# A change to a kernel

A Trainium2 kernel in raw Bass. Each change is traced through the code before it is run; then its result is given, and at the end why.

## The inputs

From the reference program:

~~~python
D_MODEL = 1024
BATCH = 1
SEQ = 1024
DEPTH = 2
GRID_W = 64
EPS = 1e-6
A_HEADS = 8
A_HEAD_DIM = D_MODEL // 16
A_WIDTH = A_HEADS * A_HEAD_DIM
CONV_WIDTH = 3
B_GROUPS = 4
B_GROUP_DIM = D_MODEL // 8
B_WIDTH = B_GROUPS * B_GROUP_DIM
EVEN_IN = 4 * A_WIDTH + 2 * B_WIDTH
EVEN_MIX = A_WIDTH + B_WIDTH
HEAD_DIM = 128
N_HEADS = D_MODEL // HEAD_DIM
N_KV_HEADS = N_HEADS // 4
Q_WIDTH = N_HEADS * HEAD_DIM
KV_WIDTH = N_KV_HEADS * HEAD_DIM
ODD_IN = 2 * Q_WIDTH + 2 * KV_WIDTH
ROPE_THETA = 10000.0
Q_BLOCK = 128
N_EVEN = (DEPTH + 1) // 2
N_ODD = DEPTH // 2
DEPTH_2 = 1
D_MIX = 2 * D_MODEL
D_POOL = D_MIX // 2
D_MLSTM = D_MIX - D_POOL
POOL_WINDOWS = (2, 4, 8, 16)
N_POOL_GROUPS = len(POOL_WINDOWS)
POOL_GROUP_DIM = D_POOL // N_POOL_GROUPS
N_HEADS_2 = 4
HEAD_DIM_2 = D_MLSTM // N_HEADS_2
QKV_BLOCK = 4
N_QKV_BLOCKS = D_MLSTM // QKV_BLOCK
CONV_WIDTH_2 = 5
CHUNK = 128
N_DIRS = 2
NEG_INF = -1e30
_drawn_inputs = setup_inputs
def setup_inputs(seed=0):
    out = dict(first_inputs(seed))
    for name, value in second_inputs(seed + 1).items():
        if name != "x":
            out[name + "_2"] = value
    return out
def setup_inputs(seed=0):
    import zlib
    import numpy as np
    out = dict(_drawn_inputs(seed))
    spreads = {}
    factors = {'norm_odd': 8.0, 'q_gain': 8.0, 'k_gain': 8.0, 'conv_b_2': 4.996}
    for name, (base, spread) in spreads.items():
        noise = np.random.default_rng([zlib.crc32(name.encode()), seed]).standard_normal(out[name].shape)
        drawn = base * np.exp(spread * noise) if base else spread * noise
        out[name] = __import__('jax').numpy.asarray(drawn.astype(out[name].dtype))
    for name, factor in factors.items():
        out[name] = (out[name] * factor).astype(out[name].dtype)
    return out
~~~

## The kernel

This version passes the check below. Parts that the changes do not touch are left out, as marked.

~~~python
from contextlib import ExitStack
import numpy as np
import concourse.bass as bass
from concourse import mybir
P = 128
S = 1024
D = 1024
KT = D // P
HALF = 512
EPS = 1e-6
F32 = mybir.dt.float32
F32R = mybir.dt.float32r
# ... lines 13 to 17 left out
HEADS, KV_HEADS = 8, 2
GROUP = HEADS // KV_HEADS
QT = S // P
# ... lines 21 to 31 left out
BASE = np.cumsum([0, EVEN_IN, EVEN_OUT, ODD_IN, ODD_OUT, SEC_IN, SEC_OUT]).tolist()
# ... lines 33 to 46 left out
    def link(instruction, semaphore=None):
# ... lines 48 to 55 left out
def build(nc, x_t, weight_units, channel_params, ident_in, dft_d, dft_s, rope, edge, block_mask,
          qkv_blocks, gate_w, gate_b, pool_w, reset_mask, out):
    ctx = ExitStack()
    with ctx:
        def sem(name):
            return ctx.enter_context(nc.semaphore(name))
# ... lines 62 to 92 left out
        w_hi = keep("w_hi", [P, 2, KT * P], F32R)
        w_lo = keep("w_lo", [P, 2, KT * P], F32R)
# ... lines 95 to 100 left out
        opb_hi = keep("opb_hi", [P, KT, S], F32R)
        opb_lo = keep("opb_lo", [P, KT, S], F32R)
# ... lines 103 to 127 left out
        pt_b_lo = nc.alloc_sbuf_tensor_at("pt_b_lo", [P, QT, 2 * P], F32R, offset=at[0])
        v_all = keep("v_all", [P, KV_HEADS, 2, QT, P], F32R)
        v_hi, v_lo = v_all[:, :, 0, :, :], v_all[:, :, 1, :, :]
        pt_hi = keep("pt_hi", [P, QT, 2 * P], F32R)
        pt_lo = keep("pt_lo", [P, QT, 2 * P], F32R)
# ... lines 133 to 140 left out
        pt_b_hi = nc.alloc_sbuf_tensor_at("pt_b_hi", [P, QT, 2 * P], F32R, offset=at[0])
        k_all = keep("k_all", [P, KV_HEADS, 2, S], F32R)
# ... lines 143 to 231 left out
        pair = [ctx.enter_context(nc.psum_tensor(f"pair{i}", [P, S], F32)) for i in range(2)]
        aux = ctx.enter_context(nc.psum_tensor("aux", [P, 4 * HALF], F32))
# ... lines 234 to 238 left out
        w_split = sem("w_split")
# ... lines 240 to 243 left out
        unit_done = sem("unit_done")
        pair_free = [sem(f"pair_free{i}") for i in range(2)]
# ... lines 246 to 262 left out
        q_scaled, z_scaled = sem("q_scaled"), sem("z_scaled")
        raw_ready = sem("raw_ready")
        qhi_ready, q_ready = sem("qhi_ready"), sem("q_ready")
        bg_done, bg_free = sem("bg_done"), sem("bg_free")
        vt_ready, vtr_done, vhi_ready, v_ready = sem("vt_ready"), sem("vtr_done"), sem("vhi_ready"), sem("v_ready")
        szq_ready, s_done, neg_ready, exp_done = sem("szq_ready"), sem("s_done"), sem("neg_ready"), sem("exp_done")
        p_ready, t_done, pt_hi_ready, pt_ready = sem("p_ready"), sem("t_done"), sem("pt_hi_ready"), sem("pt_ready")
        pv_done, yq_done = sem("pv_done"), sem("yq_done")
# ... lines 271 to 286 left out
        ab_done = sem("ab_done")
        cq_ready, gr_loaded = sem("cq_ready"), [sem(f"gr_loaded{i}") for i in range(2)]
        kw_ready, upd_done, state_ready, acp_ready, h_done = (
            sem("kw_ready"), sem("upd_done"), sem("state_ready"), sem("acp_ready"), sem("h_done"))
        ht_read = sem("ht_read")
        bn_ready, rh_ready, ln_done, ht_done = sem("bn_ready"), sem("rh_ready"), sem("ln_done"), sem("ht_done")
        bd_made, m_done, shift_ready, skip_ready = (
            sem("bd_made"), sem("m_done"), sem("shift_ready"), sem("skip_ready"))
        mz_in = [sem(f"mz_in{i}") for i in range(2)]
        out_made, out_stored = sem("out_made"), [sem(f"out_stored{i}") for i in range(2)]
        def last_unit(job):
            return job if job < BASE[5] else BASE[5] + Y3_UNITS.index((job - BASE[5], 1))
        def wait_job(eng, job):
            eng.wait_ge(unit_done, last_unit(job) + 1)
        OP0 = {"even": 0, "y1": KT, "odd": 2 * KT, "y2": 3 * KT, "in": 4 * KT, "y3": 5 * KT}
        UNIT0 = {"even": BASE[0], "y1": BASE[1], "odd": BASE[2], "y2": BASE[3], "in": BASE[4], "y3": BASE[5]}
        Y0 = {"y1": 0, "y2": KT, "y3": 2 * KT}
        Y_DRAM = {"y1": y1_dram, "y2": y2_dram, "y3": y3_dram}
        THROUGH = {"y1": KT - 2, "y2": KT - 1, "y3": 2 * KT - 2}
        STORED = {"y1": (0, 0), "y2": (3, 3), "y3": (7, 6)}
        def stored(layer, n):
            return 16 * (STORED[layer][n % 2] + n // 2 + 1)
        def back(layer, k):
            before = {"y1": 0, "y2": int(k < THROUGH["y1"]),
                      "y3": int(k % KT < THROUGH["y1"]) + int(k % KT < THROUGH["y2"])}[layer]
            return 16 * (before + k // KT + 1)
        def out_buffer(h):
            return out_e if h < LAST else out_last
# ... lines 315 to 329 stand in the diff
            if h >= 1 or n in (0, 2):
                return aux[:, 0:S]
            return pair[0][:, :] if n == 5 else aux[:, S:2 * S]
        PREP_FROM = 1
        SCORES_AT = {7: (0, 8)}
        WEIGH_AT = (8, 9)
        LAST = MH - 1
        DECAY_AT = [{3: (0, 3), 4: (3, 6), 5: (6, 8), 6: (8, 11), 7: (11, 14), 8: (14, 16)}] + \
            [{1: (0, 4), 2: (4, 8), 3: (8, 12), 4: (12, 16)}] * LAST
        SPREAD = {(0, 0): (0,), (0, 1): (1, 2), (0, 2): (3, 4), (0, 3): (5, 6), (0, 4): (7,)}
        OWN = {(1, 10): (3,), (1, 11): (4,), (1, 13): (2,), (1, 14): (5,),
               (0, 0): (1,), (0, 1): (6,), (0, 2): (0,), (0, 3): (7,)}
        AT_END = {(1, 9): (4,), (1, 10): (3,), (1, 11): (5,)}
        STATS_AT = [SPREAD] * (LAST - 1) + [OWN, AT_END]
        FACTOR_AT = [5] * LAST + [4]
        SHIFT_AT = [6] * LAST + [5]
        LN_AT = [{6: (0, 1), 7: (2, 3, 4), 8: (5, 6), 9: (7,)}] * LAST + \
            [{6: (0, 1), 7: (2, 3), 8: (4, 5), 9: (6, 7)}]
        SKIP_AT = [(10, 12)] * LAST + [(10, 11)]
        TURN_AT = [(11, 14)] * LAST + [(11, 13)]
        GAIN_AT = [(12, 15)] * LAST + [(12, 14)]
        EARLY_HI = {0: 0, 1: 1, 12: 2, 13: 3}
        def sums_before(h, n, d):
            return NDIR * CH * h + NDIR * n + d
        ROWS_AT = 2
        block = ctx.enter_context(nc.Block())
        @block.sync
        def _(sp):
            loaded = [0]
            def weights_to(n):
                for u in range(loaded[0], min(n, UNITS)):
                    if u >= 3:
                        sp.wait_ge(w_split, u - 2)
# ... lines 363 to 382 left out
            for k in range(4, KT):
                sp.dma_start(xa[:, k, :], x_t[k]).then_inc(x_loaded[k], 16)
            weights_to(3)
            sp.dma_start(ident[:, :], ident_in).then_inc(consts, 16)
            sp.dma_start(tab_d[:, :, :], dft_d).then_inc(tables_in, 16)
            sp.dma_start(tab_s[:, :, :, :], dft_s).then_inc(tables_in, 16)
            for j in range(AB):
                weights_to(6 * j + 9)
                store_y("y1", 2 * j, y_a)
                store_y("y1", 2 * j + 1, y_a)
                if j == 2:
                    sp.wait_ge(rstd_ready, 1)
                    for k in range(THROUGH["y1"]):
                        sp.wait_ge(y_stored[k % 2], stored("y1", k))
                        sp.dma_start(y1_in[k], y1_dram[k]).then_inc(y_in[k], 16)
            weights_to(BASE[2] + 3)
            for k in range(KT):
                sp.wait_ge(x_done, k + 1)
                sp.dma_start(x1_dram[k], xa[:, k, :]).then_inc(x_stored, 16)
            sp.wait_ge(unit_done, BASE[2])
            sp.dma_start(rope_sb[:, :, :], rope).then_inc(rope_in, 16)
            for h in range(HEADS):
                weights_to(min(BASE[2] + 11 + 2 * h, BASE[3] + 3))
                store_y("y2", h, y_b)
                if h == HEADS - 2:
                    sp.wait_ge(unit_done, BASE[3])
                    for k in range(THROUGH["y2"]):
                        load_y("y2", k, opb_raw, KT)
                    sp.wait_ge(s_done, QT * HEADS)
                    for k in (0, 1, 2, 3, 6, 7, 4, 5):
                        if k == 4:
                            sp.wait_ge(pv_done, 4 * HEADS - 1)
                        sp.dma_start(xc[:, k, :], x1_dram[k]).then_inc(x_loaded[k], 16)
            weights_to(BASE[3] + 4)
            sp.wait_ge(op_ready, OP0["y2"] + KT)
            sp.dma_start(blocks_d[:, :, :, :], qkv_blocks[1]).then_inc(consts_d, 16)
            sp.dma_start(bmask_d[:, :], block_mask).then_inc(consts_d, 16)
            sp.dma_start(gw_sb[:, :, :], gate_w).then_inc(consts_d, 16)
            sp.dma_start(gb_sb[:, :], gate_b).then_inc(consts_d, 16)
            sp.dma_start(edge_sb[:, :, :, :], edge).then_inc(consts_d, 16)
            for k in range(KT):
                weights_to(BASE[3] + 5 + k)
                sp.wait_ge(x_done, KT + k + 1)
                sp.dma_start(x2_dram[k], xc[:, k, :]).then_inc(x_stored, 16)
            sp.wait_ge(rstd_ready, 4)
            sp.dma_start(r_dram, rstd_c[:, :]).then_inc(r_stored, 16)
            for g in range(2):
                sp.dma_start(pw_sb[:, g, :, :], pool_w[g]).then_inc(pw_loaded[g], 16)
            for g in range(4):
                weights_to(BASE[4] + 15 + 4 * g)
                store_y("y3", 2 * g, y_d)
                store_y("y3", 2 * g + 1, y_d)
                if g + 2 < 4:
                    sp.dma_start(pw_sb[:, g % 2, :, :], pool_w[g + 2]).then_inc(pw_loaded[g % 2], 16)
                if g == 2:
                    sp.wait_ge(gate_ready, 1)
                    sp.dma_start(gate_dram[:, :], gate_rows[:, :]).then_inc(gate_stored, 16)
            def load_bm(h):
                if h >= 1:
                    sp.wait_ge(wt_made, NDIR * h)
                for d in range(NDIR):
                    sp.dma_start(bm_b[:, d, :], bm_dram[MH * d + h:MH * d + h + 1, :]
                                 .broadcast_to([P, S])).then_inc(bm_loaded, 16)
# ... lines 446 to 457 left out
            for t in range(KT):
# ... lines 459 to 461 left out
                if t == ROWS_AT:
# ... lines 463 to 468 left out
                    for d in range(NDIR):
                        for n, row in enumerate((a_row, t_row, f_row, b_row)):
# ... lines 471 to 487 left out
            sp.wait_ge(unit_done, BASE[5])
            sp.wait_ge(mz_stored[0], 16 * KT // 2)
            sp.wait_ge(mz_stored[1], 16 * KT // 2)
            def load_rows(h, half):
                if h >= 1:
                    sp.wait_ge(cq_ready, NDIR * ((CH - 1) * (h - 1) + (CH // 2 - 1 if half == 0 else CH - 1)))
                for d in range(NDIR):
                    cols = slice(0, HALF) if half == d else slice(HALF, S)
# ... lines 496 to 536 left out
            for k in range(KT):
                if k < 6:
                    sp.wait_ge(op_ready, OP0["y3"] + KT + k + 1)
                elif k == 6:
# ... lines 541 to 545 left out
            for half in range(2):
                cols = slice(half * HALF, (half + 1) * HALF)
# ... lines 548 to 553 left out
        def _(pool):
            def split(u):
                pool.wait_ge(w_loaded[u % 3], 16 * (u // 3 + 1))
                if u >= 2:
                    pool.wait_ge(unit_done, u - 1)
                    pool.wait_ge(w_split, u - 1)
                pool.tensor_copy(w_hi[:, u % 2, :], w_raw[:, u % 3, :]).then_inc(w_hi_done, 1)
                pool.wait_ge(w_hi_done, u + 1)
                pool.tensor_tensor(w_lo[:, u % 2, :], w_raw[:, u % 3, :], w_hi[:, u % 2, :],
                                   ALU.subtract).then_inc(w_split, 1)
            def split_begin(u):
                pool.wait_ge(w_first[u], 16)
                pool.tensor_copy(w_hi[:, u, 0:HALF], w_raw[:, u, 0:HALF]).then_inc(w_half, 1)
                pool.wait_ge(w_half, 2 * u + 1)
                pool.tensor_tensor(w_lo[:, u, 0:HALF], w_raw[:, u, 0:HALF], w_hi[:, u, 0:HALF],
                                   ALU.subtract).then_inc(w_half, 1)
            def split_rest(u):
                pool.wait_ge(w_loaded[u], 16)
                pool.tensor_copy(w_hi[:, u, HALF:S], w_raw[:, u, HALF:S]).then_inc(w_hi_done, 1)
                pool.wait_ge(w_hi_done, u + 1)
                pool.tensor_tensor(w_lo[:, u, HALF:S], w_raw[:, u, HALF:S], w_hi[:, u, HALF:S],
                                   ALU.subtract).then_inc(w_split, 1)
# ... lines 576 to 590 left out
            def scaled(h, n, d):
                c = n if d == 0 else CH - 1 - n
                cols = slice(c * P, (c + 1) * P)
# ... lines 594 to 598 left out
                elif h >= 1:
# ... lines 600 to 616 left out
        def _(pe):
            def unit(u, job, hi, lo, layer, kt0=0, wait_operand=False, first=True, last=True, slots=None, read=None):
                pe.wait_ge(w_split, u + 1)
                if first and job >= 2:
                    pe.wait_ge(pair_free[bank(job)], job // 2)
# ... lines 622 to 627 left out
                mm.then_inc(unit_done, 1)
            def unit_tile(u, job, hi, lo, k, kt0=0, first=True, last=True, slots=None):
                acc = pair[bank(job)]
                khi = slots[kt0 + k] if slots else kt0 + k
                wh = w_hi[:, u % 2, k * P:(k + 1) * P]
                wl = w_lo[:, u % 2, k * P:(k + 1) * P]
                for n, (w, x, kx) in enumerate(((wh, hi, khi), (wh, lo, kt0 + k), (wl, hi, khi))):
                    for half in range(2):
                        cols = slice(half * HALF, (half + 1) * HALF)
# ... lines 637 to 640 left out
            def high_products(u, k, hi, slot, acc=None, first=True):
                acc = pair[bank(u)] if acc is None else acc
                for w in (w_hi, w_lo):
                    for half in range(2):
                        cols = slice(half * HALF, (half + 1) * HALF)
                        pe.matmul(acc[:, cols], w[:, u % 2, k * P:(k + 1) * P], hi[:, slot, cols],
                                  start=(first and k == 0 and w is w_hi), stop=False)
            def low_products(u, k, lo, last, acc=None, kt0=0):
                acc = pair[bank(u)] if acc is None else acc
                for half in range(2):
                    cols = slice(half * HALF, (half + 1) * HALF)
                    mm = pe.matmul(acc[:, cols], w_hi[:, u % 2, k * P:(k + 1) * P], lo[:, kt0 + k, cols],
                                   start=False, stop=(last and k == KT - 1))
                return mm
            def first_pair(u, layer, hi, lo, slots=tuple(range(KT)), last=True, free=None, between=None, begun=0,
                           acc=None):
                pe.wait_ge(w_split, u + 1)
                pe.wait_ge(pair_free[bank(u)], u // 2)
# ... lines 659 to 661 left out
                pe.wait_ge(w_split, u + 2)
                pe.wait_ge(pair_free[bank(u + 1)], (u + 1) // 2)
# ... lines 664 to 670 left out
                mm.then_inc(unit_done, 1)
# ... lines 672 to 677 left out
                mm.then_inc(unit_done, 1)
            def norm_stats(n, acc, o):
                pe.wait_ge(acc_ready, (KT - 1) * (n + 1))
                for half in range(2):
                    cols = slice(half * HALF, (half + 1) * HALF)
                    mm = pe.matmul(o[:, cols], ones[:, :], acc[:, cols], start=True, stop=True)
                mm.then_inc(stat_done, 1)
            def half_products(u, job, half, hi, lo, kt0, first, last, between=None):
                cols = slice(half * HALF, (half + 1) * HALF)
                for k in range(KT):
                    wh = w_hi[:, u % 2, k * P:(k + 1) * P]
                    wl = w_lo[:, u % 2, k * P:(k + 1) * P]
                    slot = HI_SLOT[kt0 + k]
                    for n, (w, x) in enumerate(((wh, hi[:, slot, cols]), (wh, lo[:, kt0 + k, cols]),
                                                (wl, hi[:, slot, cols]))):
                        mm = pe.matmul(pair[bank(job)][:, cols], w, x, start=(first and k == 0 and n == 0),
# ... lines 694 to 697 left out
            def half_stats(half, acc, last, o):
                cols = slice(half * HALF, (half + 1) * HALF)
# ... lines 700 to 702 left out
            def last_pair(u, job, hi, lo):
                pe.wait_ge(w_split, u + 1)
                pe.wait_ge(pair_free[bank(job)], job // 2)
                half_products(u, job, 0, hi, lo, 0, True, False)
                pe.wait_ge(w_split, u + 2)
# ... lines 708 to 717 left out
            for half in range(2):
                cols = slice(half * HALF, (half + 1) * HALF)
# ... lines 720 to 723 left out
                for n, (w, x) in enumerate(((w_hi, op_hi), (w_hi, op_lo), (w_lo, op_hi))):
                    pe.matmul(pair[0][:, cols], w[:, 0, 0:P], x[:, 0, cols], start=(n == 0), stop=False)
            for k in range(1, KT + LAG):
                if k < KT:
                    if k == KT // 2:
                        pe.wait_ge(w_split, 1)
                    pe.wait_ge(op_ready, k + 1)
                    mm = unit_tile(0, 0, op_hi, op_lo, k)
                    if k == KT - 1:
                        mm.then_inc(unit_done, 1)
                if k >= LAG:
                    if k == LAG:
                        pe.wait_ge(w_half, 4)
                    if k == LAG + KT // 2:
                        pe.wait_ge(w_split, 2)
                    mm = unit_tile(1, 1, op_hi, op_lo, k - LAG)
            mm.then_inc(unit_done, 1)
# ... lines 741 to 753 left out
                    else:
                        pe.matmul(o, parts[:, 2 * k1, :], tab_d[:, 0, :], start=True, stop=False)
                        mm = pe.matmul(o, parts[:, 2 * k1 + 1, :], tab_d[:, 1, :], start=False, stop=True)
                mm.then_inc(fft1_done, 1)
            def fft_time(j):
                pe.wait_ge(spec_ready, j + 1)
                for k1 in range(RADIX):
                    o = aux[:, k1 * P:(k1 + 1) * P]
                    pe.matmul(o, spec[:, k1, 0:P], tab_s[:, 0, k1, :], start=True, stop=False)
                    mm = pe.matmul(o, spec[:, k1, P:2 * P], tab_s[:, 1, k1, :], start=False, stop=True)
                mm.then_inc(fft2_done, 1)
            for j in range(AB):
                for i in range(6):
                    u = 6 * j + i
                    if u >= 2:
                        unit(u, u, op_hi, op_lo, "even", read=even_read if u == BASE[1] - 1 else None)
                    if i == (3 if j == 0 else 1):
                        fft_channels(j)
                    if i == (4 if j == 0 else 2):
                        fft_time(j)
            first_pair(BASE[1], "y1", op_hi, op_lo)
            for e in range(2, KT):
                unit(BASE[1] + e, BASE[1] + e, op_hi, op_lo, "y1")
            def v_transpose(g):
                pe.wait_ge(vt_ready, g + 1)
                if g >= 1:
                    pe.wait_ge(v_ready, g)
                for t in range(QT):
# ... lines 782 to 787 stand in the diff
                    norm_stats(1, acc_a, aux[:, 0:S])
                unit(BASE[2] + 2 * g + 1, BASE[2] + 2 * g + 1, opb_hi, opb_lo, "odd")
                pe.wait_ge(qsq, g + 1)
                if g == 0:
                    pe.wait_ge(rstd_ready, 2)
                else:
                    pe.wait_ge(qrstd, g)
                for half in range(2):
# ... lines 796 to 820 stand in the diff
                    pe.wait_ge(bg_free, 6 * h + 2 + c)
                else:
                    pe.wait_ge(qrstd, KV_HEADS)
                pe.matmul(side_bank(h, 2 + c), ones[:, :], sq_b[:, c * HALF:(c + 1) * HALF],
                          start=True, stop=True).then_inc(qstat, 1)
            def scores(t):
                h, i = t // QT, t % QT
                if i == 0:
                    pe.wait_ge(qhi_ready, KV_HEADS + h + 1)
                    pe.wait_ge(v_ready, KV_HEADS)
                if t >= 2:
                    pe.wait_ge(exp_done, t - 1)
                b = (t % 2) * S
                g = h // GROUP
                rows = slice(i * P, (i + 1) * P)
                for n, (a, k) in enumerate(((q_hi, k_hi), (q_hi, k_lo), (q_lo, k_hi))):
                    if i == 0 and n == 2:
                        pe.wait_ge(q_ready, KV_HEADS + h + 1)
                    for half in range(2):
                        cols = slice(half * HALF, (half + 1) * HALF)
                        mm = pe.matmul(aux[:, b + half * HALF:b + (half + 1) * HALF],
                                       a[:, h % 2, rows], k[:, g, cols],
                                       start=(n == 0), stop=(n == 2))
                mm.then_inc(s_done, 1)
            def turn(t):
                pe.wait_ge(p_ready, t + 1)
                if t >= 1:
                    pe.wait_ge(pt_ready, t)
                else:
                    pe.wait_ge(bg_free, 6)
                for k in range(QT):
                    mm = pe.transpose(pair[0][:, k * P:(k + 1) * P],
                                      prob[:, t % 2, k * P:(k + 1) * P], ident[:, :])
                mm.then_inc(t_done, 1)
            def weigh_half(m, half):
                if half == 0:
                    pe.wait_ge(pt_ready, 2 * m + 2)
                    if m >= 1:
                        pe.wait_ge(yq_done, m)
                g = m // 4 // GROUP
                p_hi, p_lo = weights_of(m)
                for k in range(half * QT // 2, (half + 1) * QT // 2):
                    for n, (v, p) in enumerate(((v_hi, p_hi), (v_hi, p_lo), (v_lo, p_hi))):
                        mm = pe.matmul(pair[1][:, HALF:HALF + 2 * P], v[:, g, k, :], p[:, k, :],
# ... lines 865 to 874 stand in the diff
            piece(0, 1, 0, (2, 3))
# ... lines 876 to 882 stand in the diff
                    if i == 0:
# ... lines 884 to 894 stand in the diff
                    piece(h + 1, 1, 0, (i - 4,))
                elif i >= 4:
                    piece(h + 1, 1, (i - 4) // 2, (3,) if i % 2 else (0, 1, 2))
            for t in range(QT * HEADS):
                h, i = t // QT, t % QT
                if i == 4 and h + 1 < HEADS:
                    q_stats(h + 1, 1)
                turn(t)
                if i == 6:
                    beside(t)
                if t + 2 < QT * HEADS:
                    scores(t + 2)
                if t // 2 > DEFERRED:
                    weigh_half(t // 2 - 1, t % 2)
                if i != 6:
                    beside(t)
                if h == HEADS - 1 and i >= QT - 2:
                    if i == QT - 2:
                        pe.wait_ge(w_split, BASE[3] + 1)
                        pe.wait_ge(exp_done, QT * HEADS - 1)
                    for k in ((0, 1, 2) if i == QT - 2 else (3, 4)):
                        pe.wait_ge(hi_ready, OP0["y2"] + k + 1)
                        high_products(BASE[3], k, opb_hi, k, aux[:, 0:S])
                if i % 2 and t // 2 < DEFERRED:
                    for half in range(2):
                        weigh_half(t // 2, half)
            for half in range(2):
                weigh_half(4 * HEADS - 1, half)
            def values_read():
                pe.wait_ge(yq_done, 4 * HEADS)
            pe.wait_ge(pt_ready, QT * HEADS)
            first_pair(BASE[3], "y2", opb_hi, opb_lo, free=values_read, begun=5, acc=aux[:, 0:S])
            for e in range(2, KT):
                unit(BASE[3] + e, BASE[3] + e, opb_hi, opb_lo, "y2")
                if e == 3:
                    pe.wait_ge(bdt_ready, 3 * KT)
                    pe.wait_ge(x_done, KT + 1)
                    for i in range(3 * KT):
                        t, which = i // 3, i % 3
                        pos = (t if which < 2 else KT + t) * 16
                        mm = pe.matmul(aux[:, pos:pos + 16], bdt[:, i, :], gw_sb[:, which * KT + t, :],
                                       start=(which != 1), stop=(which != 0))
                    mm.then_inc(weff_done, 1)
            pe.wait_ge(weff_ready, 1)
            def gates(t):
                for half in range(2):
                    cols = slice(half * HALF, (half + 1) * HALF)
# ... lines 942 to 958 left out
            for g in range(4):
                for i in range(4):
# ... lines 961 to 963 left out
                    if i >= 2:
# ... lines 965 to 969 left out
                        for half in range(2):
                            cols = slice(half * HALF, (half + 1) * HALF)
# ... lines 972 to 991 left out
            def prepare(h, n):
                if h == 0:
# ... lines 994 to 996 left out
                    if order == 4:
                        pe.wait_ge(pair_free[0], (BASE[5] - 2) // 2 + 1)
# ... lines 999 to 1005 left out
                if n < 2:
                    for half in range(2):
                        cols = slice(half * HALF, (half + 1) * HALF)
# ... lines 1009 to 1040 left out
            pe.wait_ge(pair_free[1], (BASE[5] - 1) // 2 + 1)
            def inside(h, m):
# ... lines 1043 to 1051 left out
                mm = pe.matmul(pair[0][:, d * HALF:d * HALF + VE], kw_t[:, h % 2, d, c * P:(c + 1) * P],
# ... lines 1053 to 1056 left out
            for h in range(MH):
                for m in range(NDIR * CH):
# ... lines 1059 to 1061 left out
                    if n >= 1:
                        pe.wait_ge(state_ready, NDIR * ((CH - 1) * h + n - 1) + d + 1)
                        pe.wait_ge(cq_ready, NDIR * ((CH - 1) * h + n - 1) + d + 1)
                        for i in range(2):
                            mm = pe.matmul(pair[0][:, d * HALF:d * HALF + VE], cq[:, n % 2, d, i, :],
# ... lines 1067 to 1070 left out
                    elif h + 1 < MH:
# ... lines 1072 to 1104 left out
            for n, (e, i) in enumerate(Y3_UNITS):
                if n == 2:
                    pe.wait_ge(w_split, BASE[5] + n + 1)
                    for k in range(KT):
                        pe.wait_ge(hi_ready, OP0["y3"] + KT + k + 1)
                        high_products(BASE[5] + n, k, o_hi, HI_SLOT[KT + k], pair[bank(BASE[5])], first=False)
                    for k in range(KT):
                        pe.wait_ge(op_ready, OP0["y3"] + KT + k + 1)
                        mm = low_products(BASE[5] + n, k, o_lo, True, pair[bank(BASE[5])], kt0=KT)
                    mm.then_inc(unit_done, 1)
                elif 3 <= n < 2 * KT - 2:
# ... lines 1116 to 1119 left out
        def _(act):
# ... lines 1121 to 1141 left out
            def y_hi(layer, k, src, hi, slot=None):
                if layer == "y1" and k < THROUGH["y1"]:
                    act.wait_ge(even_read, k + 1)
                else:
                    act.wait_ge(unit_done, UNIT0[layer])
# ... lines 1147 to 1166 left out
            for j in range(AB):
# ... lines 1168 to 1171 left out
                link(act.activation(bu[:, :, :].rearrange("p a b -> p (a b)"), pair[u % 2][:, :],
                                     ACT.Copy), bu_ready)
                signal(pair_free[u % 2])
# ... lines 1175 to 1177 left out
                link(act.activation(ax_sb[:, :], pair[(u + 1) % 2][:, :], ACT.Copy), ax_ready)
                signal(pair_free[(u + 1) % 2])
# ... lines 1180 to 1201 left out
            for e in range(KT):
                act.wait_ge(x_done, e + 1)
                gained(e, xa, "norm_odd", opb_hi)
# ... lines 1205 to 1209 left out
            def raw_square(c, cols):
                act.wait_ge(q_scaled, c + 1)
# ... lines 1212 to 1224 left out
            whole = slice(0, S)
            for g in range(KV_HEADS):
# ... lines 1227 to 1235 left out
            def columns(c):
                return slice(c * HALF, (c + 1) * HALF)
            def q_square_half(h, c):
                raw_square(KV_HEADS + 2 * h + c, columns(c))
            def q_swap_half(h, c):
                raw_swap(columns(c))
            def q_sums(h, c):
                act.wait_ge(qstat, KV_HEADS + 2 * h + c + 1)
                link(act.activation(rstd_b[:, columns(c)], side_bank(h, 2 + c), ACT.Copy))
                signal(bg_free)
            def q_hi_head(h):
                if h >= 2:
                    act.wait_ge(s_done, QT * (h - 1))
                split_hi(KV_HEADS + h, q_hi[:, h % 2, :], whole)
            def gate_silu(h):
                act.wait_ge(z_scaled, 2 * h + 2)
                link(act.activation(sz_q[:, h % 2, :], sz_q[:, h % 2, :], ACT.Silu), szq_ready)
            def exponentials(t):
                act.wait_ge(neg_ready, t + 1)
                if t >= 2:
                    act.wait_ge(t_done, t - 1)
                link(act.activation(prob[:, t % 2, :], aux[:, (t % 2) * S:(t % 2 + 1) * S], ACT.Exp,
                                     bias=stat_b[:, t % 2, 0:1], scale=SCORE_SCALE,
                                     accum_out=stat_b[:, t % 2, 1:2]), exp_done)
            def turned(t):
                act.wait_ge(t_done, t + 1)
                m = t // 2
                if m >= 1:
                    act.wait_ge(pv_done, m if m <= DEFERRED else m - 1)
                link(act.activation(weights_of(m)[0][:, :, (t % 2) * P:(t % 2 + 1) * P],
                                     pair[0][:, :].rearrange("p (k q) -> p k q", k=QT),
                                     ACT.Copy), pt_hi_ready)
            for c in range(2):
                q_square_half(0, c)
                q_swap_half(0, c)
            for c in range(2):
                q_sums(0, c)
            head_ln(rstd_b[:, :], whole)
            head_rstd()
            q_hi_head(0)
            exponentials(0)
            for t in range(QT * HEADS):
                h, i = t // QT, t % QT
# ... lines 1279 to 1286 stand in the diff
                    q_swap_half(h + 1, 0)
                if i == 1:
                    gate_silu(h)
                if beside and i == 3:
                    q_square_half(h + 1, 1)
                    q_sums(h + 1, 0)
                    q_swap_half(h + 1, 1)
                if beside and i == 4:
                    head_ln(rstd_b[:, :], whole)
                if beside and i == 5:
                    head_rstd()
                    q_hi_head(h + 1)
                if not beside and i >= 3:
                    y_hi("y2", i - 3, opb_raw[:, i - 3, :], opb_hi)
            for k in range(QT - 3, KT - 1):
                y_hi("y2", k, opb_raw[:, k, :], opb_hi)
            y_hi("y2", KT - 1, y_b[:, (KT - 1) % 2, :], opb_hi)
            for k in range(KT):
                act.wait_ge(x_done, KT + k + 1)
                link(act.activation(op_hi[:, k, :], xc[:, k, :], ACT.Copy, scale=gain_both[:, k:k + 1]), hi_ready)
                square(2, k, xc, sq_c, acc_c)
            norm_ahead(eps2_col)
            act.wait_ge(stat_done, 3)
            link(act.activation(rstd_g[:, :], aux[:, S:2 * S], ACT.Ln, bias=eps2_col[:, :], scale=1.0 / D))
            act.wait_ge(stat_done, 4)
            link(act.activation(rstd_c[:, :], aux[:, 0:S], ACT.Ln, bias=eps_col[:, :], scale=1.0 / D))
            link(act.activation(rstd_g[:, :], rstd_g[:, :], ACT.Exp, scale=-0.5), rstd_ready)
            link(act.activation(rstd_c[:, :], rstd_c[:, :], ACT.Exp, scale=-0.5), rstd_ready)
            act.wait_ge(x_stored, 32 * KT)
# ... lines 1316 to 1336 left out
            def gate_factors():
                d0, d1 = slice(0, MH), slice(32, 32 + MH)
# ... lines 1339 to 1349 left out
            def take(h, n):
# ... lines 1351 to 1356 left out
                chunks = slice(4 * (n % 2), 4 * (n % 2) + 4)
                if n < 2:
                    dst = kw_t[:, b, n, :]
                elif n < 4:
# ... lines 1361 to 1375 left out
            def decayed(h, q):
# ... lines 1377 to 1382 left out
                cols = slice(c * P, (c + 1) * P)
# ... lines 1384 to 1417 left out
            def sum_copy(h, m):
# ... lines 1419 to 1423 left out
                link(act.activation(num_a[:, n % 2, d, :], pair[0][:, d * HALF:d * HALF + VE],
# ... lines 1425 to 1463 left out
            for half in range(2):
                cols = slice(half * HALF, (half + 1) * HALF)
# ... lines 1466 to 1473 left out
        def _(dve):
# ... lines 1475 to 1496 left out
            def free(unit_no):
                signal(pair_free[unit_no % 2])
# ... lines 1499 to 1504 left out
            for half, (made, done) in enumerate(((x_half_hi, x_half_op), (hi_ready, op_ready))):
                cols = slice(half * HALF, (half + 1) * HALF)
# ... lines 1507 to 1523 left out
            for j in range(AB):
# ... lines 1525 to 1547 left out
                link(dve.tensor_tensor(u_pad[:, 1:S + 1], pair[u % 2][:, :], ax_sb[:, :], ALU.mult), prod_done)
# ... lines 1549 to 1558 left out
                by_token(sz_b[:, :], pair[u % 2][:, :])
# ... lines 1560 to 1571 left out
                link(dve.tensor_tensor(cv[:, :], pair[u % 2][:, :], cv[:, :], ALU.mult))
# ... lines 1573 to 1580 left out
                by_token(y_a[:, 1, :], pair[u % 2][:, :])
# ... lines 1582 to 1587 left out
            def add_residual(unit0, k, x):
                job = unit0 + k
                wait_job(dve, job)
                src = aux[:, 0:S] if job == BASE[3] else pair[bank(job)][:, :]
                link(dve.tensor_tensor(x[:, k, :], src, x[:, k, :], ALU.add), x_done)
                signal(pair_free[bank(job)])
            for k in range(KT):
                add_residual(BASE[1], k, xa)
                gained_low(k, xa, col("norm_odd", k), OP0["odd"], opb_hi, opb_lo)
# ... lines 1597 to 1613 left out
            whole = slice(0, S)
            for g in range(KV_HEADS):
                u = BASE[2] + 2 * g
                wait_job(dve, u)
                by_token(q_raw[:, 0, :], pair[u % 2][:, :])
                signal(q_scaled)
# ... lines 1620 to 1623 left out
                by_token(prob[:, g, :], pair[u % 2][:, :])
# ... lines 1625 to 1631 left out
            def q_rotate_half(h, c):
                rotate(KV_HEADS + 2 * h + c, "q_gain", slice(c * HALF, (c + 1) * HALF))
            def head_columns(c):
                return slice(c * HALF, (c + 1) * HALF)
            def q_token_half(h, c):
                u = BASE[2] + 4 + 2 * h
                if c == 0:
                    dve.wait_ge(bg_done, 2 * h + 1)
                else:
                    dve.wait_ge(unit_done, u + 1)
                cols = head_columns(c)
                link(dve.tensor_tensor(q_raw[:, 0, cols], side_bank(h, c), rstd_a[:, cols], ALU.mult), q_scaled)
                signal(bg_free)
                if c == 1:
                    signal(pair_free[u % 2])
            def z_token_half(h, c):
                u = BASE[2] + 5 + 2 * h
                if c == 0:
                    dve.wait_ge(bg_done, 2 * h + 2)
                else:
                    dve.wait_ge(unit_done, u + 1)
                cols = head_columns(c)
                link(dve.tensor_tensor(sz_q[:, h % 2, cols], side_bank(h, 4 + c), rstd_a[:, cols], ALU.mult),
                     z_scaled)
                signal(bg_free)
                if c == 1:
                    signal(pair_free[u % 2])
            def q_lo_head(h):
                split_lo(KV_HEADS + h, q_lo[:, h % 2, :], q_hi[:, h % 2, :], whole)
# ... lines 1661 to 1667 left out
            def normalise(t):
                dve.wait_ge(exp_done, t + 1)
                link(dve.reciprocal(stat_b[:, t % 2, 3:4], stat_b[:, t % 2, 1:2]))
                link(dve.tensor_scalar(prob[:, t % 2, :], prob[:, t % 2, :], stat_b[:, t % 2, 3:4], None,
                                ALU.mult), p_ready)
            def turned_low(t):
                dve.wait_ge(pt_hi_ready, t + 1)
                cols = slice((t % 2) * P, (t % 2 + 1) * P)
                p_hi, p_lo = weights_of(t // 2)
                low_part(p_lo[:, :, cols], pair[0][:, :].rearrange("p (k q) -> p k q", k=QT),
                         p_hi[:, :, cols], pt_ready)
            def gate_values(n):
                h, m = n // 4, n % 4
                dve.wait_ge(pv_done, n + 1)
                if m == 0:
                    dve.wait_ge(szq_ready, h + 1)
                    if h >= 2:
                        dve.wait_ge(y_stored[h % 2], stored("y2", h - 2))
                cols = slice(m * 2 * P, (m + 1) * 2 * P)
                link(dve.tensor_tensor(y_b[:, h % 2, cols], pair[1][:, HALF:HALF + 2 * P],
                                sz_q[:, h % 2, cols], ALU.mult), yq_done)
                if m == 3:
                    signal(y_made)
            for c in range(2):
                q_token_half(0, c)
            for c in range(2):
                q_rotate_half(0, c)
            scale_head(KV_HEADS)
            q_lo_head(0)
            for c in range(2):
                z_token_half(0, c)
            maxima(0)
            maxima(1)
            normalise(0)
            for t in range(QT * HEADS):
                h, i = t // QT, t % QT
                beside = h + 1 < HEADS
                if beside and i in (1, 3):
                    q_token_half(h + 1, i // 2)
                if beside and h >= 1 and i == 0:
# ... lines 1708 to 1717 stand in the diff
                if t + 2 < QT * HEADS:
                    maxima(t + 2)
                if beside and i == 5:
                    q_lo_head(h + 1)
                m = t // 2 - 1
                if m >= 0 and t % 2 == (0 if m < DEFERRED else 1):
                    gate_values(m)
                if beside and i in (3, 4):
                    q_rotate_half(h + 1, i - 3)
            gate_values(4 * HEADS - 1)
            for k in range(KT - 1):
                low(k, opb_raw[:, k, :], OP0["y2"], opb_hi, opb_lo)
            low(KT - 1, y_b[:, (KT - 1) % 2, :], OP0["y2"], opb_hi, opb_lo)
            def block_diagonal(dst, blocks, mask, done=None):
                link(dve.tensor_tensor(dst.rearrange("p (m o) -> p m o", o=4),
                                       blocks.unsqueeze(1).broadcast_to([P, 32, 4]),
                                       mask[:, :].unsqueeze(2).broadcast_to([P, 32, 4]), ALU.mult), done)
            for k in range(KT):
                dve.wait_ge(x_loaded[k], 32)
                add_residual(BASE[3], k, xc)
                gained_low(k, xc, gain_both[:, k:k + 1], OP0["in"], op_hi, op_lo)
                accumulate(2, k, sq_c, acc_c, acc_g)
                if k < 2:
                    dve.wait_ge(consts_d, 80)
                    for i in range(12 * k, 12 * k + 12):
                        block_diagonal(bdt[:, i, :], blocks_d[:, i % 3, i // 3, :], bmask_d, bdt_ready)
                if k == 3:
                    dve.wait_ge(weff_done, 1)
                    link(dve.tensor_copy(gw_eff[:, :, :].rearrange("p a b -> p (a b)"),
                                         aux[:, 0:2 * KT * 16]), weff_ready)
            def token_scaled(u, dst, done=None):
                wait_job(dve, u)
                link(dve.tensor_tensor(dst, pair[u % 2][:, :], rstd_g[:, :], ALU.mult), done)
# ... lines 1751 to 1772 left out
            for g, w in enumerate(WINDOWS):
# ... lines 1774 to 1808 left out
            d0, d1 = slice(0, MH), slice(32, 32 + MH)
# ... lines 1810 to 1948 left out
            for h in range(MH):
                for n in range(CH):
# ... lines 1951 to 1953 left out
                    elif h >= 1:
# ... lines 1955 to 2000 left out
            def last_sum(half):
                cols = slice(half * HALF, (half + 1) * HALF)
                dve.wait_ge(half_done, half + 1)
                link(dve.tensor_tensor(xf[:, KT - 1, cols], pair[bank(BASE[5] + KT - 1)][:, cols],
                                       xf[:, KT - 1, cols], ALU.add), x_done)
            def final(half, k):
                cols = slice(half * HALF, (half + 1) * HALF)
# ... lines 2008 to 2019 left out
def _tables():
# ... lines 2021 to 2038 left out
    for g, w in enumerate(WINDOWS):
# ... lines 2040 to 2055 left out
        cols, k0 = b if isinstance(b, tuple) else (b, 0)
# ... lines 2057 to 2059 left out
def kernel(**inputs):
# ... lines 2061 to 2072 left out
    for g in range(KV_HEADS):
        units += _units(w, [cols(HEADS + g)[pair_order], cols(HEADS + KV_HEADS + g)])
    for h in range(HEADS):
        units += _units(w, [cols(h)[pair_order], cols(HEADS + 2 * KV_HEADS + h)])
# ... lines 2077 to 2113 left out
~~~

## The check

Each version is built for the chip and then run in the instruction-level simulator with its race detector on. The run must end, and the outputs must be finite and agree with the reference within bounds. A version can fail by a data race, a semaphore race, a deadlock, NaN or inf, wrong values, a read of memory that it has not written, or a refusal by the build. The simulator fills memory that was never written with NaN and refuses most reads of bytes that still belong to an earlier tile.

## Change 1, to the kernel above

~~~diff
--- before.py
+++ after.py
@@ -315,15 +315,15 @@
         def side_bank(h, n):
             if h >= 1:
                 return pair[1][:, 0:HALF]
-            return (pair[1][:, 0:HALF], pair[1][:, HALF:S], aux[:, 0:HALF], aux[:, HALF:S],
-                    pair[0][:, 0:HALF], pair[0][:, HALF:S])[n]
+            return (pair[0][:, 0:HALF], pair[0][:, HALF:S], aux[:, 0:HALF], aux[:, HALF:S],
+                    pair[1][:, 0:HALF], pair[1][:, HALF:S])[n]
         def bank(job):
             return (job + (job >= BASE[5])) % 2
         def updates(d):
             return pair[1][:, :] if d else aux[:, S:2 * S]
-        DEFERRED = 4 * (HEADS - 2) + 1
+        DEFERRED = 4 * (HEADS - 2)
         def weights_of(m):
-            return (pt_b_hi, pt_b_lo) if m > DEFERRED and m % 2 == 0 else (pt_hi, pt_lo)
+            return (pt_b_hi, pt_b_lo) if m > DEFERRED and m % 2 != DEFERRED % 2 else (pt_hi, pt_lo)
         PREP = 6
         FIRST_PREP = (0, 1, 2, 4, 5, 3)
         def prep_bank(h, n):
@@ -782,6 +782,24 @@
                     mm = pe.transpose(aux[:, 2 * HALF + t * P:2 * HALF + (t + 1) * P],
                                       prob[:, g, t * P:(t + 1) * P], ident[:, :])
                 mm.then_inc(vtr_done, 1)
+            def piece(h, which, c, quarters):
+                u = BASE[2] + 4 + 2 * h + which
+                cols = slice(c * HALF, (c + 1) * HALF)
+                bank = side_bank(h, 4 * which + c)
+                if quarters[0] == 0:
+                    pe.wait_ge(w_split, u + 1)
+                    if h == 1 and which == 0 and c == 0:
+                        pe.wait_ge(z_scaled, 1)
+                    elif h >= 1:
+                        pe.wait_ge(bg_free, 6 * h + 4 * which + c)
+                for k in range(2 * quarters[0], 2 * quarters[-1] + 2):
+                    wh = w_hi[:, u % 2, k * P:(k + 1) * P]
+                    wl = w_lo[:, u % 2, k * P:(k + 1) * P]
+                    for n, (w, x) in enumerate(((wh, opb_hi), (wh, opb_lo), (wl, opb_hi))):
+                        mm = pe.matmul(bank, w, x[:, k, cols], start=(k == 0 and n == 0),
+                                       stop=(k == KT - 1 and n == 2))
+                if quarters[-1] == 3:
+                    mm.then_inc(bg_done if c == 0 else unit_done, 1)
             for g in range(KV_HEADS):
                 unit(BASE[2] + 2 * g, BASE[2] + 2 * g, opb_hi, opb_lo, "odd", wait_operand=(g == 0))
                 if g == 0:
@@ -796,25 +814,10 @@
                     cols = slice(half * HALF, (half + 1) * HALF)
                     mm = pe.matmul(aux[:, cols], ones[:, :], sq_b[:, cols], start=True, stop=True)
                 mm.then_inc(qstat, 1)
+                if g == KV_HEADS - 1:
+                    pe.wait_ge(pair_free[0], (BASE[2] + 4) // 2)
+                    piece(0, 0, 0, (0, 1, 2, 3))
                 v_transpose(g)
-            def piece(h, which, c, quarters):
-                u = BASE[2] + 4 + 2 * h + which
-                cols = slice(c * HALF, (c + 1) * HALF)
-                bank = side_bank(h, 4 * which + c)
-                if quarters[0] == 0:
-                    pe.wait_ge(w_split, u + 1)
-                    if h == 1 and which == 0 and c == 0:
-                        pe.wait_ge(q_scaled, KV_HEADS + 1)
-                    elif h >= 1:
-                        pe.wait_ge(bg_free, 6 * h + 4 * which + c)
-                for k in range(2 * quarters[0], 2 * quarters[-1] + 2):
-                    wh = w_hi[:, u % 2, k * P:(k + 1) * P]
-                    wl = w_lo[:, u % 2, k * P:(k + 1) * P]
-                    for n, (w, x) in enumerate(((wh, opb_hi), (wh, opb_lo), (wl, opb_hi))):
-                        mm = pe.matmul(bank, w, x[:, k, cols], start=(k == 0 and n == 0),
-                                       stop=(k == KT - 1 and n == 2))
-                if quarters[-1] == 3:
-                    mm.then_inc(bg_done if c == 0 else unit_done, 1)
             def q_stats(h, c):
                 pe.wait_ge(qsq, KV_HEADS + 2 * h + c + 1)
                 if h >= 1:
@@ -865,10 +868,8 @@
                                        start=(k == 0 and n == 0), stop=(k == QT - 1 and n == 2))
                 if half == 1:
                     mm.then_inc(pv_done, 1)
-            pe.wait_ge(pair_free[0], (BASE[2] + 4) // 2)
+            piece(0, 0, 1, (0, 1, 2, 3))
             pe.wait_ge(pair_free[1], (BASE[2] + 4) // 2)
-            for c in range(2):
-                piece(0, 0, c, (0, 1, 2, 3))
             piece(0, 1, 0, (0, 1))
             q_stats(0, 0)
             q_stats(0, 1)
@@ -876,7 +877,7 @@
             piece(0, 1, 1, (0, 1, 2, 3))
             scores(0)
             scores(1)
-            piece(1, 0, 0, (0, 1))
+            piece(1, 0, 0, (0, 1, 2))
             def beside(t):
                 h, i = t // QT, t % QT
                 if h == HEADS - 1:
@@ -884,11 +885,11 @@
                         piece(h, 1, 1, (0, 1, 2, 3))
                     return
                 if i == 0:
-                    piece(h + 1, 0, 0, (0, 1, 2, 3) if h >= 1 else (2, 3))
+                    piece(h + 1, 0, 0, (0, 1, 2, 3) if h >= 1 else (3,))
                 if i == 1:
-                    piece(h + 1, 0, 1, (0,))
+                    piece(h + 1, 0, 1, (0, 1, 2) if h + 1 == HEADS - 1 else (0,))
                 if i == 2:
-                    piece(h + 1, 0, 1, (1, 2, 3))
+                    piece(h + 1, 0, 1, (3,) if h + 1 == HEADS - 1 else (1, 2, 3))
                 if i == 3:
                     q_stats(h + 1, 0)
                 if i >= 4 and h + 1 == HEADS - 1:
@@ -1279,8 +1280,10 @@
                 beside = h + 1 < HEADS
                 if beside and i == 4:
                     q_sums(h + 1, 1)
+                if h == HEADS - 1 and t + 1 < QT * HEADS:
+                    exponentials(t + 1)
                 turned(t)
-                if t + 1 < QT * HEADS:
+                if h < HEADS - 1:
                     exponentials(t + 1)
                 if beside and i == 1:
                     q_square_half(h + 1, 0)
@@ -1708,10 +1711,12 @@
                     z_token_half(h, 1)
                 if not beside and i < 2:
                     z_token_half(h, i)
+                if h == HEADS - 1 and t + 1 < QT * HEADS:
+                    normalise(t + 1)
                 turned_low(t)
                 if beside and h + 1 < HEADS - 1 and i == 5:
                     z_token_half(h + 1, 0)
-                if t + 1 < QT * HEADS:
+                if h < HEADS - 1:
                     normalise(t + 1)
                 if beside and i == 5:
                     scale_head(KV_HEADS + h + 1)
~~~

### Trace

**Step 1. The diff in order.**
- `side_bank`: for head 0, the two q halves move to `pair[0]`, and the two z halves to `pair[1]`. The statistics stay in `aux[:, 0:S]`.
- `DEFERRED` goes from 25 to 24. `weights_of` now gives `pt_b_*` for m > 24 with m odd, where it was m > 25 with m even.
- `piece` is defined earlier. For (1,0,0) its wait is now `z_scaled >= 1` instead of `q_scaled >= KV_HEADS + 1`.
- `piece(0,0,0)` is issued at g = 1, before `v_transpose(1)`, behind `pair_free[0]`.
- `piece(0,0,1)` now stands before the `pair_free[1]` wait.
- `piece(1,0,0)` is split as quarters (0,1,2) and then (3). Head 7's `piece(7,0,1)` is split as (0,1,2) and (3).
- ACT and DVE: in head 7, `exponentials(t+1)` and `normalise(t+1)` precede `turned(t)` and `turned_low(t)`.

**Step 2. Is `pair[0]` free for the early piece?** The units before give BASE[2] = 24 + 8 = 32. The wait is `pair_free[0] >= 18`, and the even jobs 0, 2, ..., 34 number 18. Job 34 is the second key unit, which DVE reads by `by_token(q_raw[:, 0, :], pair[u % 2][:, :])`. The statement that frees it is left out, but the old code used the same count. `pe.wait_ge(w_split, u + 1)` asks for 37. `split(36)` needs `unit_done >= 35`, which unit 34 gives, so nothing waits on work behind the piece. SP can fetch unit 36 through `weights_to(BASE[2] + 11)` once x1 is stored. No cycle here.

**Step 3. Can `q_token_half(0, 0)` now overwrite `q_raw` too early?** `bg_done` reaches 1 sooner. DVE must still leave its KV loop first, in queue order, and part of that loop is left out. The printed calls place the token half after both trips. `v_transpose(1)` writes `aux[:, S:2S]`, while the piece writes bank 0 of `pair[0]`, so the two do not overlap.

**Step 4. Head 0 and the start of head 1.** `piece(0,0,1)` writes `pair[0][:, HALF:S]`, another bank. `pair_free[1] >= 18` covers odd jobs 1 to 35 before z goes to `pair[1]`. `piece(1,0,0)` then starts in `pair[1][:, 0:HALF]`, which holds z half 0. `z_token_half(0, 0)` is the first signal of `z_scaled`, so the value 1 means that read has completed. DVE may be reading z half 1 meanwhile, which is in the next 2 KiB bank. The Trainium skill's PSUM page makes a collision a matter of the same bank and quadrant, so this is clean. `turn(0)` enters `pair[0]` behind `bg_free >= 6`: two q reads, two sums, two z reads. That wait also protects `weigh_half(0, ...)` in `pair[1]`'s high bank.

**Step 5. Split pieces.** (1,0,0) runs k = 0..5 before the loop and k = 6, 7 in `beside(0)`, with one start at k = 0 and one stop at k = 7. (7,0,1) runs k = 0..5 at t = 49 and 6, 7 at t = 50. Its wait is `bg_free >= 43`, satisfied by `q_token_half(7, 0)` at DVE's t = 49. DVE needs `bg_done` 15, issued at t = 48. `weigh_half` between them uses another bank. This holds.

**Step 6. Reordered head 7.** At t = 56, ACT runs `exponentials(57)`, needing `neg_ready` 58 and `t_done` 56. `maxima(57)` ran in DVE's t = 55 and `turn(55)` precedes. DVE's `normalise(57)` needs `exp_done` 58, which no longer depends on `turned_low(56)`. At t = 62 the call makes 63, and at t = 63 both guards skip. `exponentials(56)` comes at t = 55 in the other branch. No trip is lost or doubled, and there is no cycle.

**Step 7. DEFERRED counts.** For t//2 < 24 the weighing is immediate. At t = 48 and 49 there is none. At t = 50 and 51 m = 24 is weighed, and at t = 62 and 63 m = 30; after the loop comes m = 31. DVE's `gate_values(23)` is at t = 48 and `gate_values(24)` at t = 51, so each m occurs once. ACT waits for m = 24: `pv_done` 24, then reuses `pt_hi`. For m = 26 it waits for 25, which means m = 24 has been read. For m = 27 it waits for 26, so m = 25 has left `pt_b`. Reuse between the weight buffers themselves is ordered.

**Step 8. What memory does `pt_b` share?** `pt_b_lo` is placed at `at[0]` just before `v_all`, and `pt_b_hi` at `at[0]` just before `k_all`. Each has 8 * 256 * 4 = 8192 bytes per partition. That equals group 0 of `v_all` (2 * 8 * 128 * 4) and group 0 of `k_all` (2 * 1024 * 4). Group 0 serves heads 0 to 3, so values end at m = 15 and keys at t = 31. First use at m = 25 is therefore safe.

**Step 9. Who else takes those bytes afterwards?** SP loads `xc`, slots of 4096 bytes, in the order `(0, 1, 2, 3, 6, 7, 4, 5)`. All follow `sp.wait_ge(s_done, QT * HEADS)`. Slots 4 and 5 also follow `sp.wait_ge(pv_done, 4 * HEADS - 1)`, which is 31. Slots 6 and 7 need only the scores, as group 1 of the keys would. Slots 4 and 5 are 8192 bytes in front of them, which fits group 0 of the keys, now `pt_b_hi`. The declaration of `xc` is left out. The wait itself says these bytes are read by weighings up to m = 30 and not by m = 31. In the old selection m = 30 used `pt_b` and m = 31 used `pt_hi`/`pt_lo`, so only the `pt_b` pair fits.

**Step 10. Is 31 still enough?** Now 31 > 24 and 31 % 2 = 1 != 0, so `weights_of(31)` is `(pt_b_hi, pt_b_lo)`. `turned(62)` and `turned(63)` write `pt_b_hi`; `weigh_half(31, 0)` and `weigh_half(31, 1)` read it after the loop. `pv_done` becomes 31 at the end of `weigh_half(30, 1)`, at t = 63. SP may then issue `xa`-residual data into `xc[:, 4, :]` and `xc[:, 5, :]` while PE still reads for m = 31. `pv_done` 32 marks that read complete, and SP does not wait for it.

**Step 11. Correction and other closings.** The data in step 10 come from `x1_dram`, not from `xa` directly. No earlier SP wait helps: `unit_done >= BASE[3]` is met by the last z piece at head 7, and `s_done` 64 is met at t = 61. Neither concerns the last weighing. The DMA has a different queue from PE, so PE's program order gives nothing.

**Step 12. Weighing.** The bank moves, the early pieces and the head 7 reorder close. The parity change moves the last weighing into the bytes that SP refills after 31 completions. The reliance is on an inferred placement of `xc`, strongly supported by sizes, load order and the wait's own value. The forecast is an unordered DMA write against the matmul reads of m = 31 in SBUF, reported as a data race before any wrong value is compared.

Verdict before the run: it fails with a data race (chance of passing: 6 in 100).

### Result

The version failed with a data race.

~~~text
RaceCondition: Single-core race (core 0)
WRITE(xc_95) without proper synchronization with prior op READ(pt_b_hi_90) which is DVE instruction #617, but this WRITE is only synchronized with DVE instructions through #616. The current op is SDMA packets on HWDGE queue of SP (qSPDynamicHW) engines 0,1,2,3,4,5,6,7,8,9,10,11,12,13,14,15 (#109 on engine 0).
Prior Instruction I-14200 : DVE TensorTensor wait:S[pt_hi_ready]>=64 out=[dt.float32r@pt_b_lo_80_set+128:[[2048, 128], [256, 8], [1, 128]]] in=[dt.float32@pair0_set:[[1024, 128], [1, 1024]], dt.float32r@pt_b_hi_90_set+128:[[2048, 128], [256, 8], [1, 128]]] op=AluOpType.subtract  update:S[pt_ready]++1
Current Instruction I-362 :  SP DMACopy wait:S[pv_done]>=31 out=[dt.float32@xc_95_set+4096:[[8192, 128], [1, 1024]]] in=[dt.float32@x1_dram_set+524288:[[1024, 128], [1, 1024]]] queue=qSPDynamicHW mode=Copy oob_is_err=True cce_op=AluOpType.bypass single_packet=False ant_dge_precooked=True  update:S[x_loaded4]+=16
~~~

## Trying a fix

Step 10 already found this fault: `xc_95_set+4096` is slot 4 of `xc`, written after `pv_done` 31. The message names as prior reader `pt_b_hi_90`, read by the `turned_low(63)` instruction that waits for `pt_hi_ready` 64. `pv_done` 32 follows it through `pt_ready` 64.

~~~diff
--- before.py
+++ after.py
@@ -412,5 +412,5 @@
                     for k in (0, 1, 2, 3, 6, 7, 4, 5):
                         if k == 4:
-                            sp.wait_ge(pv_done, 4 * HEADS - 1)
+                            sp.wait_ge(pv_done, 4 * HEADS)
                         sp.dma_start(xc[:, k, :], x1_dram[k]).then_inc(x_loaded[k], 16)
             weights_to(BASE[3] + 4)
~~~

`weigh_half(31, 0)` waits for `pt_ready` 64 and the last matmul of `weigh_half(31, 1)` gives `pv_done` 32, so both the DVE and PE reads precede slots 4 and 5. No cycle appears: that weighing needs `yq_done` 31 and `y_stored` counts whose stores SP issued already, and SP's next store needs `gate_values(31)` anyway. A second race in left-out declarations or statements is the remaining risk; the buffer parity and head 7 order recount cleanly. Chance of passing: 90 in 100.

The patched version passed the check.

The run confirms that 32 is enough in the simulator and that it brings no deadlock; the patched version was not run on a chip. The patch cures the fault and keeps the whole change. It gives up the overlap of the loads of slots 4 and 5 with the last weighing. The forecast's remark that "SP's next store needs `gate_values(31)` anyway" rests on `store_y`, whose body is left out, so it is likely only.

## Why change 1 failed

The deciding rule comes from the code: a wait that releases overlaid bytes must not be met before their last use is complete, unless something else orders that use before the new write. Before the change that user was m = 30, since m = 31 had `pt_hi` and `pt_lo`, so 31 was exact. The Trainium skill's page on DMA says the semaphore wait sits on the issuing sequencer, so nothing else holds the transfer back. A chip could overwrite the weights of the last block (not run).

The trace in hindsight. The forecast was right, and steps 9 and 10 decided it. Recounting confirms its numbers: 18 even jobs up to 34, `bg_free` 43, 8192 bytes per buffer, `pv_done` 31 at t = 63. One clause of step 6 is false: `exp_done` 58 never depended on `turned_low(56)`. In the old order it stood behind ACT's `turned(56)`, and the reorder removes that. The conclusion of step 6, that there is no cycle, is unaffected. Step 10 named the matmul reads of m = 31, while the race reported is with another reader, on DVE, behind the same short wait. Step 9 inferred the placement of `xc` from sizes and load order, since its declaration is left out; the message settles that for slot 4. Steps 2 and 3 leaned on left-out parts of the key and value loop, and the patched version passes with them unchanged.

To carry over. When a change alters which iterations use an overlaid buffer, recompute the last iteration that touches it, and compare that with the count in every wait that lets another writer reuse the bytes, including waits the diff leaves alone.
